# A change to a kernel

A Trainium2 kernel in raw Bass. Each change is traced through the code before it is run; then its result is given, and at the end why.

## The inputs

From the reference program:

~~~python
D_MODEL = 1024
BATCH = 1
SEQ = 256
DEPTH = 2
CHUNK = 64
N_A_LAYERS = DEPTH // 2
N_B_LAYERS = DEPTH - N_A_LAYERS
A_HEADS = 8
A_KEY_DIM = 128
A_VAL_DIM = D_MODEL // A_HEADS
A_FORGET_DIM = A_HEADS * A_KEY_DIM
A_IN_DIM = 2 * A_FORGET_DIM + 2 * D_MODEL
B_HEADS = 16
B_HEAD_DIM = D_MODEL // B_HEADS
B_DIM = B_HEADS * B_HEAD_DIM
B_PAST_CHUNKS = 8
B_BAND = (B_PAST_CHUNKS + 1) * CHUNK
REL_CLIP = 256
N_REL = REL_CLIP + CHUNK
FFN_DIM = -(-8 * D_MODEL // (3 * 256)) * 256
NORM_EPS = 1e-6
N_MOD = 6
MASK_VALUE = -1e30
MIN_FORGET = 1e-30
DEPTH_2 = 1
MEM_LEN = 256
EPS = 1e-6
HEAD_DIM = 64
ATTN_WIDTH = D_MODEL // 2
ATTN_Q_HEADS = ATTN_WIDTH // HEAD_DIM
ATTN_KV_HEADS = 2
ATTN_REP = ATTN_Q_HEADS // ATTN_KV_HEADS
KV_WIDTH = ATTN_KV_HEADS * HEAD_DIM
WINDOW = 128
ATTN_BLOCK = 128
SGU_WIDTH = D_MODEL - ATTN_WIDTH
SGU_GROUP_DIM = 64
SGU_GROUPS = SGU_WIDTH // SGU_GROUP_DIM
SGU_CHUNK = 128
IN_WIDTH = ATTN_WIDTH + 2 * KV_WIDTH + 2 * SGU_WIDTH
X_HEADS = 4
def setup_inputs(seed=0):
    out = dict(first_inputs(seed))
    for name, value in second_inputs(seed + 1).items():
        if name != "x":
            out[name + "_2"] = value
    return out
def setup_inputs(seed=0):
    import zlib
    import numpy as np
    out = dict(_drawn_inputs(seed))
    spreads = {}
    factors = {'norm_mix': 2.833,
     'a_out_norm': 3.177,
     'kv_norm': 8.0,
     'q_norm_2': 2.971,
     'attn_sinks_2': 3.686,
     'sgu_norm_2': 5.084,
     'norm_cross_2': 8.0,
     'norm_mem_2': 6.437,
     'cq_norm_2': 8.0,
     'ck_norm_2': 8.0,
     'norm_ffn_2': 8.0}
    for name, (base, spread) in spreads.items():
        noise = np.random.default_rng([zlib.crc32(name.encode()), seed]).standard_normal(out[name].shape)
        drawn = base * np.exp(spread * noise) if base else spread * noise
        out[name] = __import__('jax').numpy.asarray(drawn.astype(out[name].dtype))
    for name, factor in factors.items():
        out[name] = (out[name] * factor).astype(out[name].dtype)
    return out
~~~

## The kernel

This version passes the check below. Parts that the changes do not touch are left out, as marked.

~~~python
from contextlib import ExitStack
import concourse.bass as bass
from concourse import mybir
P = 128
ALU = mybir.AluOpType
ACT = mybir.ActivationFunctionType
F32 = mybir.dt.float32
F32R = mybir.dt.float32r
I32 = mybir.dt.int32
U8 = mybir.dt.uint8
AX = mybir.AxisListType.X
D = 1024
DC = D // P
T = 256
TB = T // P
# ... lines 16 to 18 left out
HB = 16
NREL = 320
HW = 8
HX = 4
NE = 32
NGROUP = 4
PER = NE // NGROUP
DE = 512
CAP = 64
EPS = 1e-6
MIN_FORGET = 1e-30
MASKED = -1e30
RING = 6
SLOT = 2048
# ... lines 33 to 40 left out
    at = 0
    for name, rows in (("norm_mix", 16), ("norm_ffn", 16), ("a_lb", 8), ("kv_norm", 8), ("final_norm", 8),
                       ("norm_mix_2", 8), ("norm_cross_2", 8), ("norm_mem_2", 8), ("norm_ffn_2", 8),
                       ("a_out_norm", 1), ("out_norm_attn_2", 4), ("out_norm_sgu_2", 4), ("cq_norm_2", 2),
                       ("ck_norm_2", 2)):
# ... lines 46 to 51 left out
    slots, pieces, jobs = [], [], {}
# ... lines 53 to 58 left out
        jobs[name] = [slot("gemv", matrix, 256 * i) for i in range(n)]
# ... lines 60 to 69 left out
        jobs[job] = [bank_of({}, engine, True) for _ in range(n)]
    def piece(s, half, job, engine=None):
# ... lines 72 to 85 left out
        count = len(stretch_slots)
        n = next(i for i, done in enumerate(ROWS_DONE) if count < done)
        matrix, at, depth = (("mod0", 2 * D), ("modkv", 0), ("mod1", 0), ("mod1", 2 * D), ("mod1", 4 * D),
                             ("mod1", 5 * D))[n] + (2 if n > 3 else 1,)
# ... lines 90 to 110 left out
    def rows_first(k, at=0):
# ... lines 112 to 118 left out
        job, first = (("zf", D), ("q", -D))[i // 4]
# ... lines 120 to 123 left out
        part, first = ("v", 2 * D) if r < 4 else ("g", 3 * D)
# ... lines 125 to 136 left out
        job, matrix, first = (("kv_k", "kv", 0), ("kv_v", "kv", 0), ("b_q", "b_q", -2 * D))[i // 4]
# ... lines 138 to 155 left out
def two_blocks(nc, x, c, mod_w, mod_b, norm_mix, norm_ffn, ffn_w_in, ffn_w_out, a_w_in, a_w_out, a_lb,
# ... lines 157 to 161 left out
    slots, pieces, jobs = plan()
# ... lines 163 to 170 left out
    with ExitStack() as ctx:
        def sb(name, shape, dt=F32):
            return ctx.enter_context(nc.sbuf_tensor(name, shape, dt))
        def sem(name):
            return ctx.enter_context(nc.semaphore(name))
        ARENA = RING * SLOT + 19968
        arena = sb("arena", [P, ARENA])
        def part(at, *shape, base=RING * SLOT, rows=P):
            n = 1
            for k in shape:
                n *= k
            assert base + at + n <= ARENA
            flat = arena[0:rows, base + at:base + at + n]
            if len(shape) == 1:
                return flat
            names = "abcd"[:len(shape)]
            return flat.rearrange(f"p ({' '.join(names)}) -> p {' '.join(names)}",
                                  **{k: v for k, v in zip(names, shape)})
# ... lines 189 to 196 left out
        late = sb("late", [P, RING * SLOT + DC * T])
        vec1 = sb("vec1", [P, 112])
        vec2 = sb("vec2", [P, ROWS2])
        ident = sb("ident", [P, P])
        ones = sb("ones", [P, P])
# ... lines 202 to 205 left out
        cact = sb("cact", [P, DC, 40])
        fold = sb("fold", [P, 8])
        stat = sb("stat", [P, 64])
# ... lines 209 to 226 left out
        qB, kB = part(0, DC, T), part(2048, DC, T)
        vB = part(4096, TB, D)
        biasB = part(6144, HB, 3 * P)
        sc_sb, pr_sb, pt_sb = (part(12288 + 1024 * i, 2, 512) for i in range(3))
# ... lines 231 to 260 left out
        ps = ctx.enter_context(nc.psum_tensor("ps", [P, 8, 512], F32))
# ... lines 262 to 271 left out
        lin_out = {"act": sem("lin_out_act"), "dve": sem("lin_out_dve")}
# ... lines 273 to 289 left out
        sum_done = sem("sum_done")
        std_done = sem("std_done")
        rstd_done = sem("rstd_done")
        h_first = sem("h_first")
        acc_bank = sem("acc_bank")
        bc_done = sem("bc_done")
        scaled = sem("scaled")
        u_hi, u_lo = sem("u_hi"), sem("u_lo")
        x_ss = sem("x_ss")
# ... lines 299 to 324 left out
        def wait_out(eng, p):
            eng.wait_ge(lin_out[p["engine"]], p["turn"])
        STATS = {name: i for i, name in enumerate(
            ("mix0", "ffn0", "kv", "ffn1", "mix_2", "cross", "moe"))}
# ... lines 329 to 364 left out
        def bank(pair):
            return lin[pair[0]["out"] % 2]
# ... lines 367 to 371 left out
        FIRST = {"B": 0, "W": HB, "X": HB + HW}
        COUNT = {"B": HB, "W": HW, "X": HX}
        at_s = sem("at_s")
        at_b = sem("at_b")
        at_e = sem("at_e")
        at_p = sem("at_p")
        at_t = sem("at_t")
        at_pt = sem("at_pt")
# ... lines 380 to 387 stand in the diff
            if kind == "W":
# ... lines 389 to 408 left out
        b_rel = sem("b_rel")
        b_relt = sem("b_relt")
        b_zero = sem("b_zero")
        b_bias = sem("b_bias")
# ... lines 413 to 425 left out
        x_tp, x_tc = sem("x_tp"), sem("x_tc")
# ... lines 427 to 433 stand in the diff
        gst = part(12040, 8)
# ... lines 435 to 437 left out
        x_rstd = part(12288, 4, T)
# ... lines 439 to 444 stand in the diff
        m_acc = sem("m_acc")
        route = sem("route")
# ... lines 447 to 450 left out
        fourth_in = sem("fourth_in")
# ... lines 452 to 456 left out
        m_x = sem("m_x")
# ... lines 458 to 477 left out
        hn_tok = part(12288, TB, D)
        xe = part(14336, DC, 2 * CAP)
        tt = part(15360, 256)
        slot_gate = part(15616, 1)
        y_sb = part(15872, D)
        silu_e = part(16896, 256)
        hid_e = part(17152, 256)
# ... lines 485 to 491 stand in the diff
                     (7, gsb[:].rearrange("p a n -> p (a n)").rearrange("p (k n) -> p k n", k=1)))
# ... lines 493 to 508 stand in the diff
        CROSS_DONE = jobs["co"][-1]["turn"]
        def w_pairs(w, n):
# ... lines 511 to 520 stand in the diff
            def load_w1(n, b):
                sp.dma_start(w13[b][:, 0], w_rows(w1_2, n)).then_inc(w1_in[b], 16)
            def load_w3(n, b):
# ... lines 524 to 529 stand in the diff
                    sp.wait_ge(scaled, 8 * SCALED["mixed"] + 8)
# ... lines 531 to 533 left out
                if n >= RING:
# ... lines 535 to 537 left out
                    elif old["kind"] == "rows_first":
                        sp.wait_ge(first_mm, old["count"])
                    elif old["kind"] == "rows":
                        sp.wait_ge(rows_done, old["row_count"])
                    else:
                        sp.wait_ge(lo_done, old["pieces"][-1] + 1)
# ... lines 544 to 549 stand in the diff
            load_w2(1, 1)
            sp.wait_ge(piece_done, LAST["co"] - 1)
            load_w3(2, 2)
# ... lines 553 to 562 stand in the diff
                sp.wait_ge(m_h, 2 * n - 4)
                load_w3(n, n % 3)
                sp.wait_ge(m_y, n - 2)
                load_w2(n, n % 3)
            def load_after(n, b, done):
                sp.wait_ge(m_h, 2 * done)
# ... lines 569 to 602 left out
        def _(pool):
# ... lines 604 to 609 left out
            pool.iota(xor_i[:, 0, :].bitcast(I32), pattern=[[0, P]], base=0, channel_multiplier=1).then_inc(const_done, 1)
            pool.iota(xor_i[:, 1, :].bitcast(I32), pattern=[[1, P]], base=0, channel_multiplier=0).then_inc(const_done, 1)
# ... lines 612 to 615 left out
# ... lines 616 to 626 stand in the diff
            pool.wait_ge(b_relt, 2)
            pool.dma_start(scratch, relT[0:HB, :]).then_inc(b_rel, 16)
            pool.wait_ge(b_rel, 64)
            pool.dma_start(biasB[:, :, 0:P], bass.AP(scratch.tensor, 129, [[1, P], [3 * P, HB], [1, P]]))\
                .then_inc(b_rel, 16)
# ... lines 632 to 648 left out
            for n, sign in ((0, 1), (1, -1), (2, 1)):
                pool.affine_select(out=winmask[:, n, :], in_=winmask[:, n, :],
                                   compare_op=ALU.is_ge if sign > 0 else ALU.is_ge, fill=MASKED,
                                   base=0 if sign > 0 else -1, pattern=[[-sign, P]],
                                   channel_multiplier=sign).then_inc(w_ms, 1)
            pool.wait_ge(w_ld, 64)
# ... lines 655 to 672 stand in the diff
            pool.memset(tri, 1.0).then_inc(m_const, 1)
            pool.wait_ge(m_const, 2)
            pool.affine_select(out=tri, in_=tri, compare_op=ALU.is_gt, fill=0.0, base=0, pattern=[[1, P]],
                               channel_multiplier=-1).then_inc(m_const, 1)
        @block.scalar
        def _(act):
            split = [0]
            def hi_upto(w):
                while split[0] <= min(w, len(pieces) - 1):
                    p = pieces[split[0]]
                    act.wait_ge(slot_in[p["slot"] % RING], slot_use(p["slot"]))
                    if p["w"] >= NBUF:
                        act.wait_ge(piece_done, p["w"] - NBUF + 1)
                    act.activation(piece_buf(p, 0), piece_src(p), ACT.Copy).then_inc(hi_done, 1)
                    split[0] += 1
# ... lines 688 to 694 left out
            def root(name):
                act.wait_ge(sum_done, STATS[name] + 1)
                act.activation(stat[:, 2:4], stps[:, 0:2], ACT.Sqrt, scale=1.0 / D, bias=EPS).then_inc(std_done, 1)
            def squares(name, src, written, job=None, third=None):
                for n, chunks in enumerate(CHUNKS):
                    if job in ("b_o", "co") and n < 2:
                        hi_upto(jobs[job][2 * n + 5]["w"])
                    elif job and n < 4:
                        hi_upto(jobs[job][2 * n + 1]["w"] + LOOKAHEAD)
                    if third and n == 2:
                        hi_upto(third)
                    act.wait_ge(*written(n))
                    if n == 0:
                        for w in SQ_FREE[name]:
                            act.wait_ge(*w)
                    act.activation(sq[:, chunks, :], src[:, chunks, :], ACT.Square).then_inc(sq_done, 1)
                    if n == 0:
                        table_of(ACT.Sqrt)
            def added(job):
                return lambda n: ((h_first, ADDED[job]) if n == 3 else
                                  (lin_out["dve"], jobs[job][2 * min(n, 3)]["turn"]))
            def table_of(func, at=48):
                act.activation(stat[:, at:at + 1], ones[:, 0:1], func)
# ... lines 718 to 820 left out
            def attention_act(kind, hi_out, between=lambda i: None):
                first, n = FIRST[kind], COUNT[kind]
                r0, r1, every = runs(kind)
                def exps(i):
                    a = first + i
                    act.wait_ge(at_b, before_b(a + 1))
# ... lines 827 to 833 stand in the diff
                                       accum_out=small[:, 1, 2 * a + m:2 * a + m + 1]).then_inc(at_e, 1)
# ... lines 835 to 880 left out
            def kv_act():
# ... lines 882 to 895 left out
                for n, pair in enumerate(pairs("kv_v")):
                    result(pair)
                    act.activation(vB[:, :, 256 * n:256 * (n + 1)], bank(pair), ACT.Copy).then_inc(lin_out["act"], 1)
            kv_act()
            operand_hi("mix1", lambda c_: mod[:, 64 + c_:65 + c_], LAST["kv_v"])
# ... lines 901 to 907 stand in the diff
            queries(pairs("b_q")[1])
            def amid_b(i):
                if i == 0:
                    hi_upto(jobs["b_q"][7]["w"])
                elif i in (1, 4):
                    queries(pairs("b_q")[2 if i == 1 else 3])
                elif i in (2, 3, 5):
                    hi_upto(jobs["b_o"][{2: 1, 3: 2, 5: 3}[i]]["w"])
# ... lines 916 to 922 stand in the diff
                while 2 * drained[0] + 2 <= min(filled(min(max(i - 1, 0), HW)), 14):
                    n, pair = drained[0], FILL[2 * drained[0]:2 * drained[0] + 2]
                    act.wait_ge(piece_done, pair[1]["w"] + 1)
                    if n < 4:
                        act.activation(key_sq[:, 2 * n:2 * n + 2, :], bank(pair), ACT.Square).then_inc(x_sq, 1)
                        act.activation(kX[:, 2 * n:2 * n + 2, :], bank(pair), ACT.Copy).then_inc(lin_out["act"], 1)
# ... lines 929 to 1042 left out
            act.wait_ge(x_rs, 5)
# ... lines 1044 to 1063 stand in the diff
                act.activation(silu_e, ps[:, 0, 0:256], ACT.Silu).then_inc(m_si, 1)
                act.wait_ge(m_t, n + 1)
                act.activation(tt, ps[:, 1, 0:256], ACT.Copy).then_inc(m_tc, 1)
# ... lines 1067 to 1102 left out
        def _(dve):
# ... lines 1104 to 1155 left out
            def weighted_rows(s):
                total = rows_sum[s["stretch"]]
                dve.wait_ge(slot_in[s["n"] % RING], slot_use(s["n"]))
                for j in range(s["depth"]):
# ... lines 1160 to 1162 left out
                    else:
# ... lines 1164 to 1167 left out
                        ins = dve.scalar_tensor_tensor(out=total, in0=rows, scalar=cact[:, k, 7:8], in1=total,
                                                       op0=ALU.mult, op1=ALU.add)
                    ins.then_inc(rows_done if j == s["depth"] - 1 else rows_half, 1)
            def add_gated(job, gate):
# ... lines 1172 to 1178 stand in the diff
                    if job in ("b_o", "co") and n < 2:
# ... lines 1180 to 1260 left out
            def decayed(n):
                H = (LEVELS + [128])[n]
# ... lines 1263 to 1269 left out
            def products(n):
                H = LEVELS[n]
# ... lines 1272 to 1390 left out
            def attention_dve(kind, lo_out, between=lambda i: None, split_first=lambda: None):
                first, n = FIRST[kind], COUNT[kind]
                r0, r1, every = runs(kind)
                def scores(i):
# ... lines 1395 to 1406 left out
                    if kind == "W":
                        for m, (c0, c1) in enumerate(((0, P), (P, 3 * P))):
                            dve.scalar_tensor_tensor(out=sc_sb[:, i % 2, 1 + c0:1 + c1], in0=src[:, c0:c1],
                                                     scalar=q_rstd[:, 2 * i + m:2 * i + m + 1],
                                                     in1=winmask[:, c0 // P:c1 // P, :].rearrange("p b k -> p (b k)"),
# ... lines 1412 to 1417 stand in the diff
                    if kind == "X":
                        dve.wait_ge(at_b, at + 2)
                        dve.tensor_tensor(maxima, maxima, q_rstd[:, 2 * i:2 * i + 2], ALU.mult).then_inc(at_b, 1)
                def probs(i):
                    a = first + i
                    dve.wait_ge(at_e, 2 * a + 2)
# ... lines 1424 to 1475 left out
            def splits(job):
                for n, p in enumerate(jobs[job]):
                    lo_upto(p["w"])
                    slot_no = ("kv_k", "kv_v", "b_q").index(job) * 4 + n // 2
                    if n % 2 == 1 and slot_no in ROWS_AT:
# ... lines 1481 to 1487 stand in the diff
            dve.wait_ge(mem_rs, 1)
            for b in range(TB):
                dve.tensor_scalar(mem_diag[:, b, :], ident[:], stat[:, 54 + b:55 + b], None, ALU.mult)\
# ... lines 1491 to 1508 left out
            def amid_b(i):
                if i == 0:
# ... lines 1511 to 1518 stand in the diff
                        dve.wait_ge(x_std, 1)
                    dve.reciprocal(x_rstd[:, i, :], x_rstd[:, i, :]).then_inc(x_rs, 1)
# ... lines 1521 to 1612 left out
            dve.reciprocal(q_rstd[:, 0:4], stat[:, 16:20]).then_inc(x_rs, 1)
            dve.wait_ge(x_rs, 5)
            attention_dve("X", lambda i, o: dve.tensor_tensor(
                u[:, 1, 2 * i:2 * i + 2, :], o.rearrange("p (c t) -> p c t", c=2),
# ... lines 1617 to 1671 stand in the diff
            def route_end():
                step(dve.tensor_reduce(out=rs[:, 14, 0:1], in_=ps[:, 1, 0:NE], axis=AX, op=ALU.max))
                step(dve.tensor_scalar(flag[:, 0:1], rs[:, 14, 0:1], float(CAP), None, ALU.is_gt))
# ... lines 1675 to 1768 left out
        def _(pe):
# ... lines 1770 to 1865 left out
            def sums(name, some=range(4)):
                first = 5 * STATS[name] + 1
                for n in some:
                    for k in (2 * n, 2 * n + 1):
                        pe.wait_ge(sq_done, first + (k - 3 if n == 3 else n))
                        if k == 0 and STATS[name] > 0:
                            pe.wait_ge(std_done, STATS[name])
                        for b in range(TB):
                            o, of = stps[:, b:b + 1], ones[:, 0:1]
                            if name == "mix_2":
                                o, of = stps[:, b:b + 3:2], weigh[:, k, :]
                            mm = pe.matmul(o, sq[:, k, P * b:P * (b + 1)], of, start=(k == 0 and b == 0),
                                           stop=(k == DC - 1), skip_group_check=True)
                    if n == 3:
                        mm.then_inc(sum_done, 1)
            def warm(pair, n):
                if pair[0]["engine_before"]:
                    pe.wait_ge(lin_out[pair[0]["engine_before"]], pair[0]["turn_before"])
                for _ in range(n):
                    pe.matmul(lin[pair[0]["out"] % 2][:, 0, :], ident[:], cact[:].rearrange("p k n -> p (k n)")[:, 0:T],
                              start=True, stop=True)
# ... lines 1887 to 1996 left out
            def ffn_pe(layer, name, follows):
                spread(name)
                warm(jobs[f"gate{layer}_0"], 4)
                for i in range(FFI + 1):
# ... lines 2001 to 2034 left out
                    elif layer == 1 and i == 9:
# ... lines 2036 to 2042 stand in the diff
                    a = first + i
                    if i >= 2:
                        pe.wait_ge(at_e, 2 * (a - 1))
# ... lines 2046 to 2074 left out
                def scores_two(i):
# ... lines 2076 to 2093 stand in the diff
                    a = first + i
# ... lines 2095 to 2179 left out
            def amid_b(i):
# ... lines 2181 to 2184 left out
                elif i >= 4:
                    out_chunk((i - 4) // 2, i % 2)
# ... lines 2187 to 2197 stand in the diff
            for n in (2, 3):
# ... lines 2199 to 2320 left out
            attention_pe("X", lambda i, k: kX[:, 2 * i + k, :], lambda i, k: qX[:, 2 * i + k, :],
                         lambda i, b, m: vX[:, b, T * i + P * m:T * i + P * (m + 1)], 2,
                         between=between_x, arriving=lambda i: wait_out(pe, jobs["cq"][2 * i + 1]))
            head_out(HX - 1)
# ... lines 2325 to 2335 stand in the diff
                                   h[:, c_, P * b:P * (b + 1)], ident[:], start=(c_ % 4 == 0), stop=False,
                                   skip_group_check=True)
# ... lines 2338 to 2364 stand in the diff
                    pe.wait_ge(m_x, 2 * pair)
                    if half == 0:
                        pe.wait_ge(m_yc, copied)
                for c_ in range(4):
                    for b in range(TB):
                        mm = pe.matmul(ps[:, 6 + half, P * c_:P * (c_ + 1)],
# ... lines 2371 to 2386 stand in the diff
                            mm = pe.matmul(ps[64 * j:64 * j + 64, 0, 256 * m:256 * (m + 1)], xe[:, c_, own],
                                           (w1_at(c_) if m == 0 else w13[w_][:, 1, c_])[:, 256 * j:256 * (j + 1)],
                                           start=(c_ == 0), stop=(c_ == DC - 1))
                    mm.then_inc(m_h, 1)
# ... lines 2391 to 2437 left out
            def middle(i, at, follows=True):
                n, k, w_ = 6 * i + at, at % 2, at % 3
                loaded, pair = 32 * i + 16 * (at // 3 + 1), 3 * i + (at + 1) // 2
                if at < 3:
                    first = None
                elif isinstance(i, int) and n == 3:
                    first = (fourth_row, (fourth_in, 48))
# ... lines 2445 to 2451 stand in the diff
                    scatter(3 * i + at // 2, blocks=(0,))
                turn_e(n, k == 1)
                if k == 1 and follows:
                    gather(pair, 1, 4 * pair + 4)
                    pe.wait_ge(m_x, 2 * pair + 1)
# ... lines 2457 to 2460 left out
                else:
# ... lines 2462 to 2465 left out
                    last_down(1, w_, (w2_half, 32), m_y)
# ... lines 2467 to 2474 stand in the diff
            middle(0, 2)
# ... lines 2476 to 2514 left out
~~~

## The check

Each version is built for the chip and then run in the instruction-level simulator with its race detector on. The run must end, and the outputs must be finite and agree with the reference within bounds. A version can fail by a data race, a semaphore race, a deadlock, NaN or inf, wrong values, a read of memory that it has not written, or a refusal by the build. The simulator fills memory that was never written with NaN and refuses most reads of bytes that still belong to an earlier tile. The race detector takes semaphore waits and drains, with what follows from them, as order. Queue order serves between TensorE's matmuls and transposes, except in the row-tile case below; on another engine it does not order a compute instruction's write after an earlier compute instruction's read, whatever the distance. It also counts as data races, when nothing orders them, two engines on one PSUM bank and 32-partition quadrant, reads included; two matmuls from different row tiles of one tiling mode into one bank and quadrant; and two Pool instructions in which different Q7 cores both read or both write the same 16 partitions, the cores being counted from each operand's start partition. A wait on an engine's compute instruction covers its earlier compute instructions. Most reads of SBUF or PSUM bytes last written under another tensor's name are refused, padding included.

## Change 1, to the kernel above

~~~diff
--- before.py
+++ after.py
@@ -380,8 +380,10 @@
         at_o = sem("at_o")
         at_hi = sem("at_hi")
         at_lo = sem("at_lo")
+        def turned_back(tokens):
+            return tokens.rearrange("p (b t) -> p b t", t=P)[:, :, ::-1]
         def before_b(a):
-            return (2 * min(a, HB) + 5 * min(max(a - FIRST["W"], 0), HW) + 3 * max(a - FIRST["X"], 0))
+            return (3 * min(a, HB) + 5 * min(max(a - FIRST["W"], 0), HW) + 3 * max(a - FIRST["X"], 0))
         def runs(kind):
             if kind == "X":
                 return slice(0, 256), slice(256, 512), slice(0, 512)
@@ -427,7 +429,6 @@
         x_sq = sem("x_sq")
         x_std, x_rs = sem("x_std"), sem("x_rs")
         x_n = sem("x_n")
-        flip = part(12288, P)
         pair_ones = part(12056, P)
         q_rstd = stat[:, 32:48]
         kdup = part(15360, 2, T)
@@ -439,6 +440,7 @@
         m_hn = sem("m_hn")
         m_tok = sem("m_tok")
         m_tokc = sem("m_tokc")
+        m_ss = sem("m_ss")
         m_const = sem("m_const")
         m_wr = sem("m_wr")
         m_log = sem("m_log")
@@ -485,7 +487,7 @@
         sel = part(17408, TB, 2 * CAP)
         gate_sel = part(17664, TB, 2 * CAP)
         slot_no = part(17920, 4, 2 * CAP)
-        wr = late[:, RING * SLOT:RING * SLOT + 64 * DC].rearrange("p (k e) -> p k e", k=DC)
+        wr = late[:, RING * SLOT:RING * SLOT + (NGROUP + NE) * DC].rearrange("p (k e) -> p k e", k=DC)
         token_gain = fold[:]
         fourth_w1 = ((0, late[:, RING * SLOT:RING * SLOT + 4 * DE].rearrange("p (k n) -> p k n", k=4)),
                      (4, w1_more[:].rearrange("p (k n) -> p k n", k=3)),
@@ -493,16 +495,14 @@
         def fourth_row(k):
             at, rows = fourth_w1[0 if k < 4 else 1 if k < 7 else 2]
             return rows[:, k - at, :]
-        unite = late[:, RING * SLOT + 520:RING * SLOT + 520 + NGROUP + NE]
-        log_t = late[:, RING * SLOT + 560:RING * SLOT + 560 + T]
-        m_uni = sem("m_uni")
         m_gain = sem("m_gain")
-        logits = part(18720, TB, NGROUP + NE)
+        group_logits = part(18720, TB, NGROUP)
         tri = part(18816, P)
         M1, M2, R, G = (part(18944 + 64 * i, TB, NE) for i in range(4))
         prod = part(19200, TB, NE)
         og, og_t = part(19264, TB, NGROUP), part(19272, TB, NGROUP)
-        o1, o2, loc, loc2, eq8, eq_t = (part(19280 + 16 * i, TB, PER) for i in range(6))
+        numbered, number_100 = part(19280, TB, NE), part(19344, NE)
+        token_logits = ps[:, 6, T:T + TB * (NGROUP + NE)].rearrange("p (b e) -> p b e", b=TB)
         rs = part(19376, 16, TB)
         flag = part(19408, 4)
         slot_i = part(19456, 4 * 2 * CAP)
@@ -511,10 +511,9 @@
             return w[bass.ds(n, 1)].rearrange("o (j p k) n -> p (o j) k n", j=2, p=P)
         def w_rows(w, n):
             return w[bass.ds(n, 1)].rearrange("o (p k) n -> p (o k) n", p=P)
-        number_100 = part(19416, PER)
         both = part(19200, TB, NE)
         exp_out = part(19424, TB, NGROUP)
-        NEGATED, CHOSEN, GATE_LOGIT, ROUTED = 5, 28, 29, 31
+        CHOSEN, ROOTS, GATE_LOGIT = 23, 24, 29
         @block.sync
         def _(sp):
             sp.dma_start(x_tok, x[0].rearrange("(b p) d -> p b d", p=P)).then_inc(ld_x, 16)
@@ -524,6 +523,9 @@
                 sp.dma_start(w13[b][:, 1], w_rows(w3_2, n)).then_inc(w3_in[b], 16)
             def load_w2(n, b):
                 sp.dma_start(w2b[b].rearrange("p (j k) n -> p j k n", j=2), w_pairs(w2_2, n)).then_inc(w2_in[b], 16)
+            def load_fourth(part_):
+                at, rows = fourth_w1[part_]
+                sp.dma_start(rows, w_rows(w1_2, 3)[:, at:at + rows.shape[1], :]).then_inc(fourth_in, 16)
             for s in slots:
                 n = s["n"]
                 if n == jobs["co"][0]["slot"]:
@@ -544,6 +546,9 @@
                 sp.dma_start(slot_dst(s), slot_src(s)).then_inc(slot_in[n % RING], 16)
             sp.wait_ge(lo_done, LAST["cq"] + 1)
             load_w1(1, 1)
+            sp.wait_ge(x_ss, 4)
+            load_fourth(1)
+            load_fourth(2)
             sp.wait_ge(lo_done, jobs["co"][3]["w"] + 1)
             load_w3(1, 1)
             sp.wait_ge(lo_done, LAST["co"] + 1)
@@ -553,10 +558,8 @@
             sp.wait_ge(piece_done, LAST["co"] + 1)
             load_w1(2, 2)
             load_w2(2, 2)
-            for part_, (done, count) in ((1, (sum_done, len(STATS))), (2, (sum_done, len(STATS))), (0, (m_log, 3))):
-                at, rows = fourth_w1[part_]
-                sp.wait_ge(done, count)
-                sp.dma_start(rows, w_rows(w1_2, 3)[:, at:at + rows.shape[1], :]).then_inc(fourth_in, 16)
+            sp.wait_ge(m_log, 1)
+            load_fourth(0)
             for n in range(3, 6):
                 sp.wait_ge(m_h, 2 * n - 5)
                 load_w1(n + 1, n % 3)
@@ -616,11 +619,6 @@
             pool.memset(attA, 0.0).then_inc(a_init, 1)
             pool.wait_ge(a_lo, HA)
             pool.dma_start(mem_tok, mem_2[0].rearrange("(b p) d -> p b d", p=P)).then_inc(ld_mem, 16)
-            pool.memset(flip, 0.0).then_inc(b_zero, 1)
-            pool.wait_ge(b_zero, 1)
-            pool.affine_select(out=flip, in_=flip, compare_op=ALU.not_equal, fill=1.0, base=1 - P,
-                               pattern=[[1, P]], channel_multiplier=1).then_inc(b_zero, 1)
-            pool.wait_ge(b_zero, 2)
             for r, n in enumerate((P, P, NREL - 2 * P)):
                 pool.dma_start(rel_rows[0:n, r, :], b_rel_bias[0][P * r:P * r + n, :]).then_inc(b_rel, 16)
             pool.memset(relT[0:HB, :], 0.0).then_inc(b_zero, 1)
@@ -655,18 +653,11 @@
             pool.affine_select(out=wRow, in_=wRow, compare_op=ALU.is_ge, fill=0.0, base=0,
                                pattern=[[0, 8], [-1, P]], channel_multiplier=1).then_inc(w_ms, 1)
             pool.wait_ge(at_s, HB + HW + HX)
-            pool.memset(wr, 0.0).then_inc(m_uni, 1)
-            pool.memset(unite, 0.0).then_inc(m_uni, 1)
-            pool.wait_ge(m_uni, 2)
             pool.dma_start(wr[:, :, 0:NGROUP], w_router_group_2.rearrange("(k p) g -> p k g", p=P)).then_inc(m_wr, 16)
             for g in range(NGROUP):
                 pool.dma_start(wr[:, :, NGROUP + PER * g:NGROUP + PER * (g + 1)],
                                w_router_expert_2[g].rearrange("(k p) e -> p k e", p=P)).then_inc(m_wr, 16)
             pool.dma_start(token_gain, norm_ffn_2.rearrange("(p k) -> p k", k=DC)).then_inc(m_wr, 16)
-            for upper in range(2):
-                pool.affine_select(out=unite, in_=unite, compare_op=ALU.not_equal, fill=1.0, base=-64 * upper,
-                                   pattern=[[-1, NGROUP + NE]], channel_multiplier=1).then_inc(m_uni, 1)
-                pool.wait_ge(m_uni, 3 + upper)
             pool.wait_ge(at_lo, 12)
             pool.iota(slot_i.bitcast(I32).rearrange("p (a b c) -> p a b c", a=4, b=2),
                       pattern=[[CAP, 4], [0, 2], [1, CAP]], base=1, channel_multiplier=0).then_inc(m_const, 1)
@@ -827,7 +818,7 @@
                     if i >= 2:
                         act.wait_ge(at_t, a - 1)
                     for m, r in enumerate((r0, r1)):
-                        src = sc_sb[:, i % 2, r] if kind == "W" else ps[:, 2 + i % 2, r]
+                        src = ps[:, 2 + i % 2, r] if kind == "X" else sc_sb[:, i % 2, r]
                         act.activation(pr_sb[:, i % 2, r], src, ACT.Exp,
                                        scale=q_rstd[:, 2 * i + m:2 * i + m + 1] if kind == "X" else 1.0,
                                        bias=small[:, 0, 2 * a + m:2 * a + m + 1],
@@ -901,7 +892,9 @@
             def queries(pair):
                 n = pairs("b_q").index(pair)
                 result(pair)
-                act.activation(qB[:, 2 * n:2 * n + 2, :], bank(pair), ACT.Copy, scale=0.125).then_inc(lin_out["act"], 1)
+                act.activation(qB[:, 2 * n:2 * n + 2, :].rearrange("p c (b t) -> p (c b) t", b=TB),
+                               turned_back(bank(pair).rearrange("p c t -> p (c t)")), ACT.Copy, scale=0.125)\
+                   .then_inc(lin_out["act"], 1)
             queries(pairs("b_q")[0])
             act.wait_ge(rows_mm, 4)
             act.activation(late_rows, ps[:, 4:6, :], ACT.Copy).then_inc(rows_sb, 1)
@@ -916,7 +909,8 @@
             def out_hi(i, o):
                 if i == 1:
                     act.wait_ge(piece_done, LAST["b_q"] + 1)
-                return act.activation(u[:, 0, i // 2, :], o[:, 0:T], ACT.Copy)
+                return act.activation(u[:, 0, i // 2, :].rearrange("p (b t) -> p b t", b=TB), turned_back(o[:, 0:T]),
+                                      ACT.Copy)
             drained = [0]
             def memory(i):
                 hi_upto(min(FILL[0]["w"] + filled(min(i - 1, HW)) + 3, LAST["cv"] + 2))
@@ -1044,20 +1038,26 @@
             act.wait_ge(x_n, 2)
             attention_act("X", lambda i, o: act.activation(
                 u[:, 0, 2 * i:2 * i + 2, :], o.rearrange("p (c t) -> p c t", c=2), ACT.Copy), between_x)
-            squares("moe", h, added("co"), "co")
-            root("moe")
-            act.wait_ge(route, NEGATED)
+            hi_upto(jobs["co"][5]["w"])
+            table_of(ACT.Sqrt)
+            hi_upto(jobs["co"][7]["w"])
+            for b, squared in enumerate((y_sb, xe.rearrange("p k s -> p (k s)"))):
+                act.wait_ge(m_tok, b + 1)
+                act.activation(squared, ps[:, 2 + 2 * b:4 + 2 * b, :].rearrange("p j n -> p (j n)"), ACT.Square,
+                               accum_out=stat[:, 10 + b:11 + b]).then_inc(m_ss, 1)
+            act.wait_ge(m_ss, 2)
+            act.activation(stat[:, 2:4], stat[:, 10:12], ACT.Sqrt, scale=1.0 / D, bias=EPS).then_inc(std_done, 1)
+            act.wait_ge(route, ROOTS)
+            for half in range(2):
+                for b in range(TB):
+                    act.activation(
+                        hn_tok[:, b, 512 * half:512 * (half + 1)].rearrange("p (k c q) -> p k c q", k=4, c=DC),
+                        ps[:, 2 + 2 * b:4 + 2 * b, :].rearrange("p j (c q k) -> p k (j c) q", c=DC // 2, k=DC)
+                        [:, 4 * half:4 * half + 4], ACT.Copy, scale=stat[:, 4 + b:5 + b]).then_inc(m_tokc, 1)
+            act.wait_ge(route, GATE_LOGIT)
             for b in range(TB):
-                act.activation(exp_out[:, b, :], logits[:, b, 0:NGROUP], ACT.Exp, bias=rs[:, 0, b:b + 1],
+                act.activation(exp_out[:, b, :], group_logits[:, b, :], ACT.Exp, bias=rs[:, 0, b:b + 1],
                                accum_out=rs[:, 1, b:b + 1]).then_inc(route_e, 1)
-            act.wait_ge(rstd_done, STATS["moe"] + 1)
-            for b in range(TB):
-                act.wait_ge(m_tok, b + 1)
-                act.activation(
-                    hn_tok[:, b, :].rearrange("p (k c q) -> p k c q", k=DC, c=DC),
-                    ps[:, 2 + 2 * b:4 + 2 * b, :].rearrange("p j (c q k) -> p k (j c) q", c=DC // 2, k=DC), ACT.Copy,
-                    scale=stat[:, 4 + b:5 + b]).then_inc(m_tokc, 1)
-            act.wait_ge(route, GATE_LOGIT)
             act.activation(rs[:, 8, :], rs[:, 7, :], ACT.Exp).then_inc(route_e, 1)
             def expert_act(n, k):
                 act.wait_ge(m_h, 2 * n + 2)
@@ -1172,7 +1172,7 @@
                 for n, pair in enumerate(pairs(job)):
                     if job == "co" and n == 3:
                         dve.wait_ge(m_wr, 96)
-                        routed = wr[:, :, 0:NGROUP + NE]
+                        routed = wr
                         gains = vec2[:, VEC["norm_ffn_2"]:VEC["norm_ffn_2"] + DC].rearrange("p (k o) -> p k o", o=1)
                         dve.tensor_tensor(routed, routed, gains.to_broadcast([P, DC, NGROUP + NE]), ALU.mult)\
                            .then_inc(m_gain, 1)
@@ -1412,6 +1412,11 @@
                                                      op0=ALU.mult, op1=ALU.add).then_inc(at_b, 1)
                         dve.wait_ge(at_b, at + 3)
                         src = sc_sb[:, i % 2, :]
+                    if kind == "B":
+                        dve.tensor_tensor(sc_sb[:, i % 2, every], src[:, every], biasB[:, i, :], ALU.add)\
+                           .then_inc(at_b, 1)
+                        dve.wait_ge(at_b, at + 1)
+                        src = sc_sb[:, i % 2, :]
                     for m, r in enumerate((r0, r1)):
                         dve.tensor_reduce(out=maxima[:, m:m + 1], in_=src[:, r], axis=AX, op=ALU.max,
                                           negate=True).then_inc(at_b, 1)
@@ -1481,7 +1486,7 @@
                         weighted_rows(jobs["rows_kv"][ROWS_AT.index(slot_no)])
             splits("kv_k")
             dve.wait_ge(b_relt, 1)
-            dve.wait_ge(b_zero, 3)
+            dve.wait_ge(b_zero, 1)
             dve.tensor_copy(relT[0:HB, 0:NREL], ps[0:HB, 2, 0:NREL]).then_inc(b_relt, 1)
             dve.wait_ge(mem_std, 1)
             dve.reciprocal(stat[:, 54:56], stat[:, 52:54]).then_inc(mem_rs, 1)
@@ -1511,8 +1516,11 @@
                     lo_upto(jobs["b_q"][7]["w"])
                 elif i in (2, 3, 5):
                     lo_upto(jobs["b_o"][{2: 1, 3: 2, 5: 3}[i]]["w"])
+            dve.wait_ge(b_rel, 96)
+            dve.wait_ge(b_bias, 2)
             attention_dve("B", lambda i, o: dve.tensor_tensor(
-                u[:, 1, i // 2, :], o[:, 0:T], u[:, 0, i // 2, :].bitcast(F32), ALU.subtract), amid_b)
+                u[:, 1, i // 2, :].rearrange("p (b t) -> p b t", b=TB), turned_back(o[:, 0:T]),
+                u[:, 0, i // 2, :].bitcast(F32).rearrange("p (b t) -> p b t", b=TB), ALU.subtract), amid_b)
             def key_norm(i):
                 if i < 4:
                     if i == 0:
@@ -1617,55 +1625,50 @@
                 u[:, 0, 2 * i:2 * i + 2, :].bitcast(F32), ALU.subtract),
                 lambda i: lo_upto(jobs["co"][1 + i]["w"]) if i < 3 else None)
             add_gated("co", None)
-            dve.wait_ge(bc_done, STATS["moe"])
-            dve.wait_ge(std_done, STATS["moe"] + 1)
-            dve.reciprocal(stat[:, 4:6], stat[:, 2:4]).then_inc(rstd_done, 1)
-            dve.wait_ge(m_log, 1)
-            dve.tensor_copy(log_t, ps[:, 6, 0:T]).then_inc(m_log, 1)
             steps = [0]
             def step(*several):
                 for ins in several:
                     ins.then_inc(route, 1)
                 steps[0] += len(several)
                 dve.wait_ge(route, steps[0])
-            def first_max(values, width, one_hot, t_, at):
+            def first_max(values, width, one_hot, t_, at, hit=None):
                 numbers = number_100[:, 0:width]
                 step(dve.tensor_reduce(out=rs[:, at, :], in_=values, axis=AX, op=ALU.max))
                 step(*[dve.scalar_tensor_tensor(out=t_[:, b, :], in0=values[:, b, :], scalar=rs[:, at, b:b + 1],
                                                 in1=numbers, op0=ALU.is_equal, op1=ALU.mult) for b in range(TB)])
                 step(dve.tensor_reduce(out=rs[:, at + 1, :], in_=t_, axis=AX, op=ALU.min))
-                step(*[dve.tensor_scalar(one_hot[:, b, :], numbers, rs[:, at + 1, b:b + 1], None, ALU.is_equal)
-                       for b in range(TB)])
+                if hit is None:
+                    step(*[dve.tensor_scalar(one_hot[:, b, :], numbers, rs[:, at + 1, b:b + 1], None, ALU.is_equal)
+                           for b in range(TB)])
+                else:
+                    step(*[dve.tensor_scalar(one_hot[:, b, :], numbers, rs[:, at + 1, b:b + 1], hit, ALU.not_equal,
+                                             ALU.mult) for b in range(TB)])
             dve.wait_ge(m_const, 3)
             step(dve.tensor_copy(slot_no.rearrange("p a b -> p (a b)"), slot_i.bitcast(I32)))
-            step(dve.tensor_scalar(number_100, slot_no[:, 0, 0:PER], -101.0, None, ALU.add))
-            dve.wait_ge(m_log, 3)
-            dve.wait_ge(rstd_done, STATS["moe"] + 1)
-            step(*[dve.tensor_scalar(logits[:, b, :], ps[:, 6, T + 36 * b:T + 36 * (b + 1)], stat[:, 4 + b:5 + b], None,
+            step(dve.tensor_scalar(number_100, slot_no[:, 0, 0:NE], -101.0, None, ALU.add))
+            dve.wait_ge(m_log, 1)
+            first_max(token_logits[:, :, 0:NGROUP], NGROUP, og, og_t, 2, -3e38)
+            barred = og.rearrange("p b (g o) -> p b g o", o=1).to_broadcast([P, TB, NGROUP, PER])
+            def by_group(m_):
+                return m_.rearrange("p b (g e) -> p b g e", g=NGROUP)
+            step(dve.tensor_tensor(by_group(prod),
+                                   token_logits[:, :, NGROUP:].rearrange("p b (g e) -> p b g e", g=NGROUP),
+                                   barred, ALU.add))
+            first_max(prod, NE, M1, numbered, 4)
+            step(dve.scalar_tensor_tensor(out=prod, in0=M1, scalar=-3e38, in1=prod, op0=ALU.mult, op1=ALU.add))
+            first_max(prod, NE, M2, numbered, 9)
+            step(dve.tensor_tensor(both, M1, M2, ALU.add))
+            assert steps[0] == CHOSEN, steps
+            dve.wait_ge(std_done, STATS["moe"] + 1)
+            step(dve.reciprocal(stat[:, 4:6], stat[:, 2:4]))
+            assert steps[0] == ROOTS, steps
+            step(dve.tensor_tensor(rs[:, 7, :], rs[:, 9, :], rs[:, 4, :], ALU.subtract),
+                 dve.scalar_tensor_tensor(out=rs[:, 0, :], in0=rs[:, 2, :], scalar=-1.0, in1=stat[:, 4:6],
+                                          op0=ALU.mult, op1=ALU.mult),
+                 *[dve.tensor_scalar(group_logits[:, b, :], token_logits[:, b, 0:NGROUP], stat[:, 4 + b:5 + b], None,
                                      ALU.mult) for b in range(TB)])
-            step(dve.tensor_reduce(out=rs[:, 0, :], in_=logits[:, :, 0:NGROUP], axis=AX, op=ALU.max, negate=True))
-            assert steps[0] == NEGATED
-            first_max(logits[:, :, 0:NGROUP], NGROUP, og, og_t, 2)
-            group = og.rearrange("p b (g o) -> p b g o", o=1).to_broadcast([P, TB, NGROUP, PER])
-            def spread_out(m_):
-                return m_.rearrange("p b (g e) -> p b g e", g=NGROUP)
-            def of_group(o_):
-                return o_.rearrange("p b (o e) -> p b o e", o=1).to_broadcast([P, TB, NGROUP, PER])
-            step(dve.tensor_tensor(spread_out(prod), logits[:, :, NGROUP:].rearrange("p b (g e) -> p b g e", g=NGROUP),
-                                   group, ALU.mult))
-            step(dve.tensor_reduce(out=loc, in_=prod.rearrange("p b (g e) -> p b e g", g=NGROUP), axis=AX,
-                                   op=ALU.add))
-            first_max(loc, PER, o1, eq8, 4)
-            step(dve.scalar_tensor_tensor(out=loc2, in0=o1, scalar=-3e38, in1=loc, op0=ALU.mult, op1=ALU.add))
-            first_max(loc2, PER, o2, eq8, 9)
-            step(dve.tensor_tensor(loc, o1, o2, ALU.add))
-            step(dve.tensor_tensor(spread_out(both), of_group(loc), group, ALU.mult))
-            assert steps[0] == CHOSEN
-            step(dve.tensor_tensor(rs[:, 7, :], rs[:, 9, :], rs[:, 4, :], ALU.subtract))
-            assert steps[0] == GATE_LOGIT
-            step(dve.tensor_tensor(spread_out(M1), of_group(o1), group, ALU.mult))
-            step(dve.tensor_tensor(spread_out(M2), of_group(o2), group, ALU.mult))
-            assert steps[0] == ROUTED
+            step(dve.tensor_tensor(rs[:, 7, :], rs[:, 7, :], stat[:, 4:6], ALU.mult))
+            assert steps[0] == GATE_LOGIT, steps
             dve.wait_ge(m_rank, 1)
             step(dve.scalar_tensor_tensor(out=R, in0=ps[:, 6, 128:192].rearrange("p (b e) -> p b e", b=TB),
                                           scalar=1.0, in1=both, op0=ALU.add, op1=ALU.mult))
@@ -2036,7 +2039,7 @@
                         pe.wait_ge(mod_done, 12)
                         columns(gsb[:].rearrange("p a n -> p (a n)"), 6, modps[:, 104:112], 2).then_inc(gemv_col, 1)
             ffn_pe(0, "ffn0", "kv")
-            def attention_pe(kind, keys, queries, values, chunks, bias=None, between=lambda i: None,
+            def attention_pe(kind, keys, queries, values, chunks, between=lambda i: None,
                              arriving=lambda i: None):
                 first, n = FIRST[kind], COUNT[kind]
                 def scores(i):
@@ -2076,18 +2079,13 @@
                     a = first + i
                     o = [ps[:, 2 + m, :] for m in range(2)]
                     for m in range(2):
-                        if i >= 2 and kind == "W":
+                        if i >= 2:
                             pe.wait_ge(at_b, before_b(a + m - 1))
-                        elif i >= 2:
-                            pe.wait_ge(at_e, 2 * (a + m - 1))
                         arriving(i + m)
-                        if bias:
-                            pe.matmul(o[m][:, 0:3 * P], flip, bias(i + m), start=True, stop=False)
                     for block_, (at, w) in enumerate(((0, 128), (128, 256))):
                         for m in range(2):
                             mm = pe.matmul(o[m][:, at:at + w], queries(i + m, 0)[:, P * block_:P * (block_ + 1)],
-                                           keys(i + m, 0)[:, 0:w], start=not bias,
-                                           stop=not (bias and block_ == 0))
+                                           keys(i + m, 0)[:, 0:w], start=True, stop=True)
                             if block_ == 1:
                                 mm.then_inc(at_s, 1)
                 def outputs_two(i):
@@ -2187,11 +2185,9 @@
             def queries_there(i):
                 if i % 4 == 0:
                     wait_out(pe, jobs["b_q"][i // 2])
-            pe.wait_ge(b_rel, 96)
-            pe.wait_ge(b_bias, 2)
             half = lambda t_, i: t_[64 * (i % 2):64 * (i % 2) + 64, i // 2, :]
             attention_pe("B", lambda i, k: half(kB, i), lambda i, k: half(qB, i),
-                         lambda i, b, m: vB[:, b, 64 * i:64 * i + 64], 1, lambda i: biasB[:, i, :], amid_b,
+                         lambda i, b, m: vB[:, b, 64 * i:64 * i + 64], 1, amid_b,
                          queries_there)
             for c_, n in ((6, 1), (7, 0), (7, 1)):
                 out_chunk(c_, n)
@@ -2325,11 +2321,14 @@
             for n in (2, 3):
                 for p in pairs("co")[n]:
                     linear(p)
-                sums("moe", [0, 1] if n == 2 else [2])
             def raw_logits(k):
-                half_ = 64 * (k % 2)
-                return pe.matmul(ps[half_:half_ + 64, 6, 0:T], wr[:, k, :], h[:, k, :], start=(k < 2), stop=(k >= DC - 2),
-                                 skip_group_check=True)
+                for b in range(TB):
+                    mm = pe.matmul(token_logits[:, b, :], h[:, k, P * b:P * (b + 1)], wr[:, k, :],
+                                   start=(k == 0 and b == 0), stop=(k == DC - 1), skip_group_check=True)
+                return mm
+            def keep_warm(n):
+                for _ in range(n):
+                    pe.matmul(ps[:, 0, 0:T], ident[:], cact[:].rearrange("p k n -> p (k n)")[:, 0:T], start=True, stop=True)
             def residual(b, some):
                 for c_ in some:
                     mm = pe.matmul(ps[:, 2 + 2 * b + c_ // 4, P * (c_ % 4):P * (c_ % 4 + 1)],
@@ -2338,27 +2337,22 @@
                 if some[-1] == DC - 1:
                     mm.then_inc(m_tok, 1)
             pe.wait_ge(m_gain, 1)
+            wait_out(pe, jobs["co"][5])
             for k in range(6):
                 raw_logits(k)
-            sums("moe", [3])
+            wait_out(pe, jobs["co"][7])
             raw_logits(6)
             raw_logits(7).then_inc(m_log, 1)
-            residual(0, range(2))
-            pe.wait_ge(m_log, 2)
-            pe.wait_ge(m_uni, 4)
-            for b in range(TB):
-                mm = pe.matmul(ps[:, 6, T + 36 * b:T + 36 * (b + 1)], log_t[:, P * b:P * (b + 1)], unite,
-                               start=True, stop=True, skip_group_check=True)
-            mm.then_inc(m_log, 1)
-            residual(0, range(2, DC))
+            residual(0, range(DC))
             residual(1, range(DC))
-            warm(jobs["co"][4:], 3)
+            keep_warm(3)
             pe.wait_ge(route, CHOSEN)
             pe.matmul(ps[:, 6, 128:160], tri, both[:, 0, :], start=True, stop=True)
             pe.matmul(ps[:, 6, 160:192], tri, both[:, 1, :], start=True, stop=False)
             pe.matmul(ps[:, 6, 160:192], ones[:], both[:, 0, :], start=False, stop=True)
             pe.matmul(ps[:, 1, 0:NE], ones[:], both[:, 0, :], start=True, stop=False)
             pe.matmul(ps[:, 1, 0:NE], ones[:], both[:, 1, :], start=False, stop=True).then_inc(m_rank, 1)
+            keep_warm(3)
             def gather(pair, half, selected, copied=0):
                 pe.wait_ge(m_s, selected)
                 if not isinstance(pair, int) or pair > 0:
@@ -2371,16 +2365,18 @@
                                        hn_tok[:, b, P * (4 * half + c_):P * (4 * half + c_ + 1)], sel[:, b, :],
                                        start=(b == 0), stop=(b == TB - 1))
                 mm.then_inc(m_g, 1)
-            def up(copied, k, w_, loaded, first=None, halves=False):
+            def up(copied, k, w_, loaded, by_half=False, first=None, halves=False):
                 own = slice(CAP * k, CAP * (k + 1))
                 w1_at, w1_there = first if first else (lambda c_: w13[w_][:, 0, c_], (w1_in[w_], loaded))
-                pe.wait_ge(m_x, copied)
+                pe.wait_ge(m_x, copied - 1 if by_half else copied)
                 for m in range(2):
                     if m == 0:
                         pe.wait_ge(*w1_there)
                     else:
                         pe.wait_ge(w3_in[w_], loaded)
                     for c_ in range(DC):
+                        if by_half and m == 0 and c_ == DC // 2:
+                            pe.wait_ge(m_x, copied)
                         if halves and m == 1 and c_ == DC // 2:
                             pe.wait_ge(w3_half, 16)
                         for j in range(2):
@@ -2445,7 +2441,7 @@
                 else:
                     v_ = (at - 1) % 3
                     first = (lambda c_: w13[v_][:, 0, c_], (w1_in[v_], 32 * i + 16 * ((at - 1) // 3 + 1)))
-                up(n + 2 - k, k, w_, loaded, first, halves=not follows)
+                up(n + 2 - k, k, w_, loaded, first=first, halves=not follows)
                 if k == 1 and follows:
                     gather(pair, 0, 4 * pair + 4, 2 * n)
                 elif k == 0:
@@ -2467,8 +2463,9 @@
                     last_scatter(1, 2 * NE, (m_yl, NE // 2), m_all)
             pe.wait_ge(m_tokc, 2)
             gather(0, 0, 4)
+            pe.wait_ge(m_tokc, 4)
             gather(0, 1, 4)
-            up(2, 0, 0, 16)
+            up(2, 0, 0, 16, by_half=True)
             turn_e(0, False)
             down(0, 0, 16)
             middle(0, 1)
~~~

### Trace

**Step 1. Inventory, in diff order.**
- `turned_back` is new; `before_b` counts 3 per B head instead of 2.
- `flip` (12288) goes; semaphore `m_ss` comes.
- `wr` shrinks to 36 columns × 8.
- `unite`, `log_t`, `m_uni` and `logits` go. `group_logits` (18720, 8 columns), `numbered` (19280) and `token_logits` (PSUM bank 6, columns 256:328) come, and `number_100` moves to 19344.
- `CHOSEN, ROOTS, GATE_LOGIT = 23, 24, 29`.
- SP: `load_fourth(1)` and `(2)` move to `x_ss` 4, and part 0 to `m_log` 1.
- Pool: the flip, `wr` and `unite` memsets and selects go.
- ACT: B exps read `sc_sb`; query and output copies are reversed; the moe norm is taken from the token squares in banks 2-5; `m_tokc` reaches 4.
- DVE: bias add for B, `b_zero` 1, moved `b_rel`/`b_bias` waits, routing rewritten.
- PE: bias matmul and its waits removed, the moe `sums` removed, `raw_logits` per token, `keep_warm`, `by_half`.

**Step 2. Reversed queries.** `biasB` is loaded with `[[1, P], ..., [1, P]]`, so row p serves query 127-p. The removed `flip` matmul turned those rows. `turned_back` now writes query 127-p to column p of each 128 block, so score row p meets bias row p. Outputs have reversed query columns, and both `out_hi` and the DVE subtract turn them back. For `bank(pair)`, 512 columns become 4 blocks, matching `(c b)` = 2×2. Values agree.

**Step 3. `at_b` counts.** Head 0 of B increments by 1 for the add and 2 for the maxima, giving 3. The DVE waits `at + 1` before the maxima, which closes the read of `sc_sb`. After head 15 the count is 48, and `before_b(16)` = 48. W still gives 5 and X gives 3.

**Step 4. Reuse of score banks.** PE head i+m at i=2, m=0 waits `before_b(a-1)`, here `before_b(1)` = 3. That covers head 0's PSUM read, since ACT no longer reads the bank. For m=1 it is 6, covering head 1. A middle trip, i=8, m=1, waits `before_b(8)` = 24, heads 0 to 7. The last pair, i=14, m=1, waits 42, heads 0 to 13, and head 13 is the last user of bank 3.

**Step 5. Removed PE waits on `b_rel` and `b_bias`.** Could head 0 overwrite bank 2 while `relT` is copied from it? `queries_there(0)` waits for the ACT copy of `b_q`, which needs PE pieces whose low halves the DVE splits after `splits("kv_k")` and the copy, as far as the printed order shows. The bias reader is now the DVE, which has both waits. `biasB` ends at 12288 and overlaps `pair_ones` at 12056. The lines that write `pair_ones` are left out, so nothing is concluded there.

**Step 6. `b_zero` and `wr`.** Only the `relT` memset precedes the DVE's wait, so 1 is right. The `wr` DMAs fill columns 0:4 and four groups of 8, all 36. With `token_gain` that makes 6×16 = 96 = the `m_wr` wait. No byte of the smaller `wr` is left unwritten.

**Step 7. Fourth expert.** Part 0 overwrites `wr`. It waits `m_log` 1, on `raw_logits(7)`, which also covers the earlier PE reads. `fourth_in` still sums to 48. The lines that show the last earlier uses of `w1_more` and `gsb` are in part left out.

**Step 8. Token norm on ACT.** `m_tok` 1 is given when banks 2 and 3 are complete. ACT squares them while PE writes banks 4 and 5, so the banks are disjoint. Scratch `xe` covers 14336:15360, formerly `pt_sb`; PE's attention reads precede `m_tok`. The Sqrt waits `m_ss` 2. `std_done` becomes 7 = `STATS["moe"] + 1`. The copies give `m_tokc` 2 after half 0 and 4 after half 1, matching the gathers.

**Step 9. Routing counts and arithmetic.** Steps: slot copy 1, numbers 2, first `first_max` (1+2+1+2) 8, add 9, second 15, mask 16, third 22, `both` 23 = `CHOSEN`. The reciprocal gives 24. The next step has four instructions, 28, and the multiply 29. The asserts hold. Numbers run -100 to -69, so the minimum picks the first hit. Barred experts hold about -3e38, with no overflow. Arena ends: `numbered` 19344, `number_100` 19376, then `rs`.

**Step 10. Bank 6 between PE and DVE.** Question: is the DVE finished with `token_logits` when PE next writes bank 6? PE runs `pe.wait_ge(route, CHOSEN)`, then `pe.matmul(ps[:, 6, 128:160], tri, both[:, 0, :], ...)` and two into `ps[:, 6, 160:192]`. So it may write bank 6 from `route` = 23.

On the DVE, `CHOSEN` comes after `both`. It then waits `std_done`, takes step 24, and issues `dve.tensor_scalar(group_logits[:, b, :], token_logits[:, b, 0:NGROUP], stat[:, 4 + b:5 + b], ...)` for b = 0 and 1. These increment `route` toward 28 and read bank 6, columns 256:260 and 292:296, on all 128 partitions.

PE has no wait for 28. The DVE's next wait on PE's rank products is `m_rank` 1, after step 29. The `std_done` wait comes from ACT after `m_tok` 2, which precedes the rank matmuls and cannot order them against these reads. Disjoint columns do not help: the Trainium skill's PSUM page says a TensorE write and a VectorE read on one bank and quadrant collide whatever the address. The removed code copied all logits to SBUF before `CHOSEN`, so the unordered read is new.

**Step 11. Remaining places.** `keep_warm` writes bank 0, apart from `ps[:, 1, 0:NE]` in bank 1. The first one follows the wait for `co[7]`. `up(..., by_half=True)` waits `m_x` 1, then 2 at c_=4, matching the halves gathered. In `raw_logits` only k=0, b=0 has `start`; b=1 finds cleared bits and overwrites, then both accumulate.

**Step 12. Weighing.** The open points in steps 5 and 7 rest on unseen lines. Step 10 rests on printed lines alone and holds on every schedule, because no semaphore path joins the two accesses. The forecast is a data race: the rank matmuls write PSUM bank 6 while the DVE's group-logit scaling reads it.

Verdict before the run: it fails with a data race (chance of passing: 4 in 100).

### Result

The version failed with a data race.

~~~text
PsumBankConflict: PSUM bank conflict (core 0): DVE READ(ps) and the earlier PE WRITE(ps) both use PSUM bank 6, partitions 0-31, and nothing orders them: the earlier instruction is PE instruction #7076 and engine DVE is only synchronized with PE instructions through #7070.
Prior Instruction I-12416 :  PE Matmult out=[dt.float32@ps_set+3232:[[4096, 128], [1, 32]]] in=[dt.float32@arena_set+31488:[[32256, 128], [1, 32]], dt.float32@ones_set:[[128, 128], [1, 128]]] start_tensor_calc=False stop_tensor_calc=True tile_size=(128, 128) tile_position=(0, 0) 
Current Instruction I-4210 : DVE TensorScalarPtr out=[dt.float32@arena_set+31008:[[32256, 128], [1, 4]]] in=[dt.float32@ps_set+3328:[[4096, 128], [1, 4]], dt.float32@stat_set+4:[[64, 128], [1, 1]]] op0=AluOpType.mult reverse0=False op1=AluOpType.bypass reverse1=False apply_transpose=False is_tensor_scalar_addr=False is_scalar_tensor_tensor=False is_tensor_tensor_scan=False negate_second_output=False  update:S[route]++1
~~~

## Trying a fix

Step 10 found this: PE #7076 is the `ones[:]` rank matmul into `ps[:, 6, 160:192]`, and DVE I-4210 reads `token_logits` of block 0 from bank 6. PE's wait on `CHOSEN`, 23, precedes those reads; it must wait for `GATE_LOGIT`, 29, which follows both.

~~~diff
--- before.py
+++ after.py
@@ -2347,5 +2347,5 @@
             residual(1, range(DC))
             keep_warm(3)
-            pe.wait_ge(route, CHOSEN)
+            pe.wait_ge(route, GATE_LOGIT)
             pe.matmul(ps[:, 6, 128:160], tri, both[:, 0, :], start=True, stop=True)
             pe.matmul(ps[:, 6, 160:192], tri, both[:, 1, :], start=True, stop=False)
~~~

At `route` 29 the DVE has waited for 28, so both scalings have read bank 6 before PE writes it. The DVE next touches the bank after `m_rank`. No cycle arises: 29 needs `std_done`, which ACT gives after `m_tok` 2, issued by PE before this wait. No count moves, and later increments follow `m_rank`. The remaining risk is a fault behind this one, such as in the half-wise gathers, whose neighbouring lines are partly unseen. Chance of passing: 88 in 100.

The patched version deadlocked.

~~~text
DeadlockException: Deadlock detected!
simulate(): machine quiescent with 42 timeline(s) still parked — deadlock:
  core 0 I-12510: parked on DeviceAcquire { device: Engine { engine: PE, component: WAIT_STAGE }, role: OTHER, parts: DeviceParts { mask: 65535, mode: 0 } }
  core 0 I-12510: parked on SemWait { wait: SyncWait { sync_type: semaphore, id: 217, ant_name: Some("w3_in1"), wait_mode: sem_ge_imm, wait_value: Some(16), wait_reg: None }, receive_overhead_ns: 29 }
  core 0 I-12511: parked on DeviceAcquire { device: Engine { engine: PE, component: WAIT_STAGE }, role: OTHER, parts: DeviceParts { mask: 65535, mode: 0 } }
  core 0 I-12512: parked on DeviceAcquire { device: Engine { engine: PE, component: WAIT_STAGE }, role: OTHER, parts: DeviceParts { mask: 65535, mode: 0 } }
[cut]
~~~

### A second try, on top of the first

The first fault is gone; one that it hid now shows. PE is parked on `w3_in1` for 16, where expert 1 first uses the w3 half of `w13[1]`, so `load_w3(1, 1)` never went out. In `up` PE had already passed the `w1_in[1]` wait, so SP issued `load_w1(1, 1)`. Between the two loads SP waits only for `x_ss` 4 and `lo_done` of `co[3]`. The second must have come, as all `co` pieces were used before expert 0. That leaves `x_ss` 4, added by the change; its increments are left out, so they likely stop short of 4. The two loads formerly waited `sum_done` 7, which this version no longer reaches. They need an attainable wait no earlier in the dataflow: `m_log` 1 follows PE's earlier work and `co[7]`'s additions. A smaller `x_ss` count would be a guess.

~~~diff
--- before.py
+++ after.py
@@ -547,7 +547,4 @@
             sp.wait_ge(lo_done, LAST["cq"] + 1)
             load_w1(1, 1)
-            sp.wait_ge(x_ss, 4)
-            load_fourth(1)
-            load_fourth(2)
             sp.wait_ge(lo_done, jobs["co"][3]["w"] + 1)
             load_w3(1, 1)
@@ -560,4 +557,6 @@
             load_w2(2, 2)
             sp.wait_ge(m_log, 1)
+            load_fourth(1)
+            load_fourth(2)
             load_fourth(0)
             for n in range(3, 6):
~~~

SP now reaches `load_w3(1, 1)` on `lo_done` alone, and `m_log` 1 needs no load behind it, so no cycle forms. `fourth_in` still sums to 48. The old buffers of parts 1 and 2 should be free, since `m_log` 1 stands about where `sum_done` 7 stood, without the moe squares. The risk lies in left-out users of `w1_more` and `gsb`, an ACT access above all, and in faults of the expert phase not yet simulated. Chance of passing: 85 in 100.

The patched version passed the check.

The run confirms that the patched version ends within the bounds; it was not run on a chip. The patch cures both faults but over-orders: `route` 28 already covers both reads, so "must wait for `GATE_LOGIT`, 29" is false. With the ranks in bank 6 and the DVE's program as it stands, they must follow the reads of the step that ends at 28; only the order after step 29 is beyond need. Parts 1 and 2 lose the earlier place that the change gave them. That `x_ss` stops short of 4, and that those loads "need" a wait so late, were guesses at left-out lines. Neither hunk is proven alone.

## Why change 1 failed

The rule is the Trainium skill's PSUM page: a TensorE write and a VectorE read are kept apart by bank and 32-partition quadrant, so disjoint columns do not help. Before the change, `logits` was copied out of bank 6 before `CHOSEN`, so PE's wait on that count protected the bank.

The second fault has its own rule: an engine takes its instructions in order, so a wait for a count that never comes holds back every load behind it, needed or not. Before the change, no wait on `x_ss` stood between `load_w1(1, 1)` and `load_w3(1, 1)`; the fourth expert's loads came later.

A chip would be exposed to the race too: that page measures `PSUM_COLLISION`, wrong reads and status 1004 when such accesses overlap in time. Not run here.

The trace in hindsight. Step 10 decided the first failure, and steps 4 and 9 hold: `before_b` gives 24 and 42, and the steps reach 23, 24, 28 and 29.

Step 7 left a gap. It weighed part 0's wait and the sum of `fourth_in`, and named the last uses of `w1_more` and `gsb` as open, but did not ask whether `x_ss` reaches 4 or what stands behind that wait on SP. The race stopped the run before this showed. The count rests on left-out lines; that `load_w3(1, 1)` waits behind it is printed.

Step 5 rested on left-out lines too. The patched version keeps `pair_ones` where it is and leaves the PE bias waits out, and the simulator finds no fault there. The reversal, the counts, the split norm and the routing arithmetic stay unchanged and pass as well.

To carry over. When a change makes an engine read PSUM directly where an SBUF copy used to serve, find the wait that lets PE next write that bank in the same 32-partition quadrants and check that it counts past the last such read, whatever the columns. When a change adds a wait, add up the increments that can reach its count, and look at what stands behind it on the same engine.
